# A change to a kernel

A Trainium2 kernel in raw Bass. Each change is traced through the code before it is run; then its result is given, and at the end why.

## The inputs

From the reference program:

~~~python
D_MODEL = 1024
BATCH = 1
SEQ = 512
DEPTH = 2
CHUNK = 64
N_META = 16
PAD_FRONT = 128 - N_META
Q_BLOCK = 128
NORM_EPS = 1e-6
NEG_INF = -1e30
A_HEADS = 8
A_DIM = 64
IDX_HEADS = 8
IDX_DIM = 64
IDX_SCALE = (IDX_DIM ** -0.5) * (IDX_HEADS ** -0.5)
TOPK_MAX = 256
B_HEADS = 4
B_DK = 64
B_DV = 128
GLA_GATE_RANK = 16
GLA_TAU = 16.0
C_HEADS = 4
C_DK = 64
C_DV = 128
ROPE_BASE = 10000.0
D_HEADS = 8
D_DIM = 64
REL_BUCKETS = 32
REL_MAX_DIST = 128
SPLIT_AB = (A_HEADS * A_DIM, A_HEADS * A_DIM, A_HEADS * A_DIM, A_HEADS * A_DIM,
            IDX_HEADS * IDX_DIM, IDX_DIM, IDX_HEADS,
            B_HEADS * B_DK, B_HEADS * B_DK, B_HEADS * B_DV, B_HEADS * B_DV, GLA_GATE_RANK)
SPLIT_CD = (C_HEADS * C_DK, C_HEADS * C_DK, C_HEADS * C_DV, C_HEADS * C_DV,
            D_HEADS * D_DIM, D_HEADS * D_DIM, D_HEADS * D_DIM, D_HEADS * D_DIM)
W_AB = sum(SPLIT_AB)
W_CD = sum(SPLIT_CD)
MIX_AB = A_HEADS * A_DIM + B_HEADS * B_DV
N_EVEN = (DEPTH + 1) // 2
def setup_inputs(seed=0):
    out = dict(first_inputs(seed))
    for name, value in second_inputs(seed + 1).items():
        if name != "x":
            out[name + "_2"] = value
    return out
def setup_inputs(seed=0):
    import zlib
    import numpy as np
    out = dict(_drawn_inputs(seed))
    spreads = {}
    factors = {'rel_bias': 6.849,
     'a_q_a_norm_2': 8.0,
     'a_kv_a_norm_2': 6.006,
     'a_q_head_norm_2': 8.0,
     'a_k_head_norm_2': 8.0,
     'ffn2_norm_2': 8.0,
     'a_pool_scale_2': 7.666}
    for name, (base, spread) in spreads.items():
        noise = np.random.default_rng([zlib.crc32(name.encode()), seed]).standard_normal(out[name].shape)
        drawn = base * np.exp(spread * noise) if base else spread * noise
        out[name] = __import__('jax').numpy.asarray(drawn.astype(out[name].dtype))
    for name, factor in factors.items():
        out[name] = (out[name] * factor).astype(out[name].dtype)
    return out
~~~

## The kernel

This version passes the check below. Parts that the changes do not touch are left out, as marked.

~~~python
import numpy as np
import concourse.bass as bass
from concourse import mybir
from contextlib import ExitStack
F32 = mybir.dt.float32
F32R = mybir.dt.float32r
BF16 = mybir.dt.bfloat16
ALU = mybir.AluOpType
ACT = mybir.ActivationFunctionType
AX = mybir.AxisListType
P = 128
D = 1024
KT = D // P
SEQ = 512
META = 16
# ... lines 16 to 18 left out
NT = SEQ // P
# ... lines 20 to 30 left out
LH = 4
# ... lines 32 to 38 left out
QT, QN = KT // 2, SEQ // 2
# ... lines 40 to 45 left out
def shape_constants():
# ... lines 47 to 63 left out
    lg = np.log(1.0 - 2.0 ** (-5.0 - np.arange(LH)))
# ... lines 65 to 93 left out
def bucket_constants():
    rel = np.arange(BIAS_SPAN) - (T - 1)
    n = -rel
    ret = np.where(n < 0, 16, 0)
# ... lines 98 to 100 left out
    b = ret + np.where(n < 8, n, np.minimum(large, 15))
# ... lines 102 to 114 left out
        self.weight, self.rows, self.cols, self.evac, self.form, self.bank = weight, rows, cols, evac, form, bank
        self.kts = rows[1] // P
def weight_plan():
    blocks, first = [], {}
    def add(name, weight, layer, row0, nrows, col0, ncols, evac, form="F", bank=None):
        first[name] = len(blocks)
        for c in range(col0, col0 + ncols, BC):
            w = min(BC, col0 + ncols - c)
            n = (NT + (form == "T1")) if form[0] == "T" else -(-w // P) * (1 + (form == "H"))
            j = n * ((c - col0) // BC)
            blocks.append(Block((weight, layer), (row0, nrows), [(c, w, 0)], evac * n, form, bank[j:j + n] if bank else None))
    add("iq", "w_in_ab", 0, 0, D, 2048, 512, "A", "F", [0, 1, 2, 3])
    first["narrow"] = len(blocks)
    blocks.append(Block(("w_in_ab", 0), (0, D), [(2560, 64, 0), (2560, 64, 64), (4168, 16, 128), (4168, 16, 144), (2624, 8, 160)], "DD", "W", [0, 2]))
    add("bq", "w_in_ab", 0, 0, D, 2632, 256, "D", "W", [0, 2])
    add("bk", "w_in_ab", 0, 0, D, 2888, 256, "D", "W", [0, 2])
    add("bv", "w_in_ab", 0, 0, D, 3144, 512, "A", "T1", [0, 1, 2, 3, 0, 1, 2, 3, 0, 1])
    add("bg", "w_in_ab", 0, 0, D, 3656, 512, "D", "W", [2, 0, 2, 0])
# ... lines 133 to 139 stand in the diff
    add("ck", "w_in_cd", 0, 0, D, 256, 256, "D", "W", [2, 0])
    add("cv", "w_in_cd", 0, 0, D, 512, 512, "A", "T1", [2, 3, 0, 1, 2, 3, 0, 1, 2, 3])
    add("cg", "w_in_cd", 0, 0, D, 1024, 512, "D", "F", [0, 1, 2, 3])
    add("dk", "w_in_cd", 0, 0, D, 2048, 512, "D", "W", [0, 2, 4, 6])
    add("dq0", "w_in_cd", 0, 0, D, 1536, 256, "D", "F", [6, 7])
    add("dv0", "w_in_cd", 0, 0, D, 2560, 256, "A", "T1", [6, 7, 6, 7, 6])
# ... lines 146 to 151 left out
    first["second"] = len(blocks)
    def ffn(n, which, layer):
        first[f"ffn{n}"] = len(blocks)
# ... lines 155 to 166 left out
    first["mla_in"] = len(blocks)
# ... lines 168 to 184 left out
    for b in blocks:
        b.unit0 = unit
        for i, e in enumerate(b.evac):
# ... lines 188 to 192 left out
            taken = (bank, bank + 1) if b.form == "W" else (0, 1, 2) if b.form == "S" else (bank,)
# ... lines 194 to 201 left out
def evacs_before(b, engine):
    return sum(x[0] == engine for x in UNITS[:units_before(b)])
def bank_of(u):
    return UNITS[u][2]
LOW_BEFORE, HIGH_BEFORE, SEVENS = [0], [0], []
# ... lines 207 to 213 left out
def program(nc, inp, const_in, buckets_in, out, bias_line):
    ctx = ExitStack()
    sems = {}
    def S(name):
        if name not in sems:
            sems[name] = ctx.enter_context(nc.semaphore(name))
        return sems[name]
    ps = ctx.enter_context(nc.psum_tensor("ps", [P, 8, 512], F32))
# ... lines 222 to 228 left out
    XA, XB = 16512, 20736
# ... lines 230 to 238 left out
    ident = const("ident")
    xt = at("xt", S0, [P, NT, D])
# ... lines 241 to 248 left out
    agT = at("agT", 34096, [P, 4, T])
# ... lines 250 to 279 left out
    weighed = at("weighed", XA, [P, 512])
    factors = at("factors", XA + 512, [P, 512])
    bm = at("bm", 17536, [P, 2, T])
    mx = at("mx", 37552, [P, 2 + 2 * HEADS, 1])
    lg = at("lg", 41840, [P, 2, T])
    pt_first = at("pt_first", 42896, [P, 2, 5 * P])
    pt = at("pt", XB, [P, 4, 5 * P])
# ... lines 287 to 316 left out
    soft_square = at("soft_square", 51584, [P, 512])
# ... lines 318 to 325 left out
    GH = at("GH", GA + 40, [P, KT, SEQ], F32R)
    GL = at("GL", GB - 88, [P, KT, SEQ], F32R)
    both = at("both", 29744, [P, SEQ])
# ... lines 329 to 395 left out
    def load_block(sp, b):
        blk = BLOCKS[b]
        if b >= 2:
            sp.wait_ge(S("weights_low"), LOW_BEFORE[b - 1])
# ... lines 400 to 413 left out
    def seven_left(b, name, tile, extra):
# ... lines 415 to 417 left out
        return tile[:, b % 2, 0:QT, P:2 * P] if name == "S1" else extra[:, int(name[1]) - 2, :, :]
    def seven_both(name, k):
        if name[0] == "B":
            row, col = int(name[1]) - 1, int(name[2]) - 1
            c0 = (QT * row + k) * SEQ + QN * col
# ... lines 423 to 436 left out
    def seven_high(act, b):
# ... lines 438 to 440 left out
        for name in LEFT:
# ... lines 442 to 447 left out
            nc.scalar.activation(seven_left(b, name, wh, swh), seven_full(b, name), ACT.Copy).then_inc(S("weights_high"), 1)
    def seven_low(pool, b):
        for j, name in enumerate(LEFT):
            pool.wait_ge(S("weights_high"), HIGH_BEFORE[b] + j + 1)
            nc.gpsimd.tensor_tensor(seven_left(b, name, wl, swl), seven_full(b, name), seven_left(b, name, wh, swh).bitcast(F32),
                                    ALU.subtract).then_inc(S("weights_low"), 1)
# ... lines 454 to 460 stand in the diff
                pe.wait_ge(S("gate_copy"), 3 * n + ("S2", "S4", "S3").index(left) + 1)
            elif left == "A22":
                pe.wait_ge(S("gate_mid"), n + 1)
            if first and right[0] == "T":
                pe.wait_ge(S("formed_low"), 4 * f + T_ORDER.index(right) + 1)
            o = ps[:, ACCUMULATOR[j], :]
# ... lines 467 to 472 stand in the diff
                last.then_inc(S("unit_done"), 1)
            else:
                last.then_inc(S("gate_product"), 1)
    def seven_copy(act, b):
        n = SEVENS.index(b)
        for x, bank in enumerate((0, 1, 0)):
            act.wait_ge(S("gate_product"), 5 * n + x + 1)
            nc.scalar.activation(xs[x][:, :], ps[:, bank, :], ACT.Copy).then_inc(S("gate_copy"), 1)
    def seven_dve(dve, b, r):
        n, u = SEVENS.index(b), BLOCKS[b].unit0
        a, z = slice(0, QN), slice(QN, SEQ)
        add = lambda o, x, y: nc.vector.tensor_tensor(o, x, y, ALU.add)
# ... lines 485 to 499 left out
        nc.vector.tensor_tensor(sg[:, 0, z], ps[:, 1, a], r[:, z], ALU.mult).then_inc(S("evac_dve"), 1)
# ... lines 501 to 504 left out
        nc.vector.tensor_tensor(sg[:, 1, z], ps[:, 1, z], r[:, z], ALU.mult).then_inc(S("evac_dve"), 1)
# ... lines 506 to 509 left out
    def formed_sums_dve(dve, f, names):
# ... lines 511 to 513 left out
        for name in names:
            p0, p1, after = sums[name]
            dve.wait_ge(S("formed_base"), KT * f + (QT if name == "T1" else KT))
# ... lines 517 to 529 left out
    def split_high(act, b):
# ... lines 531 to 539 left out
        nc.scalar.activation(wh[:, b % 2, 0:k, 0:w], raw[:, b % 2, 0:k, 0:w], ACT.Copy).then_inc(S("weights_high"), 1)
    def split_first_high(act, h):
        ks = slice(4 * h, 4 * h + 4)
        act.wait_ge(S("raw_ready_0" if h else "raw_first"), 16)
        nc.scalar.activation(wh[:, 0, ks, :], raw[:, 0, ks, :], ACT.Copy).then_inc(S("weights_high" if h else "first_high"), 1)
    def split_low(pool, b):
# ... lines 546 to 549 left out
        if b:
            pool.wait_ge(S("weights_high"), HIGH_BEFORE[b + 1])
        k, w = BLOCKS[b].kts, blk_cols(b)
        for k0 in range(0, k, 2):
            if b == 0 and k0 % 4 == 0:
                pool.wait_ge(S("weights_high" if k0 else "first_high"), 1)
            ks = slice(k0, min(k, k0 + 2))
            nc.gpsimd.tensor_tensor(wl[:, b % 2, ks, 0:w], raw[:, b % 2, ks, 0:w], wh[:, b % 2, ks, 0:w].bitcast(F32), ALU.subtract).then_inc(S("weights_low"), 1)
    def wait_slot(pe, u):
        for v in UNITS[u][3]:
            e, n = UNITS[v][0:2]
            pe.wait_ge(S("evac_act" if e == "A" else "evac_dve"), n)
# ... lines 562 to 564 left out
        bank = bank_of(blk.unit0 + i)
# ... lines 566 to 583 left out
    def gemm_halves(pe, b, hi, lo, ready):
        blk = BLOCKS[b]
        pe.wait_ge(S("weights_low"), LOW_BEFORE[b + 1])
# ... lines 587 to 601 left out
    def unit_steps(pe, units, hi, lo):
        for b, i in units:
            wait_slot(pe, BLOCKS[b].unit0 + i)
            for k in range(BLOCKS[b].kts):
                if i == 0 and k % 2 == 0:
                    pe.wait_ge(S("weights_low"), low_count(b, k))
                gemm_k(pe, b, i, k, hi, lo)
                yield
    SUMS_AT = {"cd": (1, 3), "ffn0": (1, KT - 1)}
    def gemm(pe, b, hi, lo, ready=None, sums=None):
        blk = BLOCKS[b]
        for i in range(len(blk.evac)):
            wait_slot(pe, blk.unit0 + i)
            for k in range(blk.kts):
                if i == 0 and k % 2 == 0:
                    pe.wait_ge(S("weights_low"), low_count(b, k))
                if i == 0 and ready:
                    ready(k)
                gemm_k(pe, b, i, k, hi, lo)
                if sums and (i, k) == SUMS_AT.get(sums, (0, KT - 1)):
                    late_sum_pe(pe, sums)
# ... lines 623 to 632 left out
    def late_high(act, name, m):
# ... lines 634 to 638 left out
        else:
            act.wait_ge(S("evac_dve"), H_READY[name] + m + 1)
# ... lines 641 to 684 left out
    def late_sum_pe(pe, name):
# ... lines 686 to 697 left out
        last.then_inc(S("norm_summed"), 1)
    def late_root_act(act, name):
        i = tiles_before[name][0]
        act.wait_ge(S("norm_summed"), i + 1)
# ... lines 702 to 733 left out
    def lat_act(act, m):
        n = tiles_before["qlat"][1] + m
        act.wait_ge(S("evac_dve"), UNITS[BLOCKS[FIRST["mla_in"]].unit0 + LAT_UNIT[m]][1])
# ... lines 737 to 740 left out
    def lat_dve(dve, m):
# ... lines 742 to 746 left out
        acc = lat_squares[:, m // 3, :]
        if m in (0, 3):
            nc.vector.tensor_copy(acc, tmp[:, m % 2, 0:SEQ]).then_inc(S("square_added"), 1)
# ... lines 750 to 762 stand in the diff
            nc.scalar.activation(rl[:, which * NT:(which + 1) * NT], ps[:, 4, which * NT:(which + 1) * NT], ACT.Sqrt, scale=-1.0 / n,
                                 bias=EPS).then_inc(S("norm_root"), 1)
    def lat_scale_dve(dve):
# ... lines 766 to 770 left out
    def chain_of(*gens):
        for g in gens:
            yield from g
# ... lines 774 to 780 left out
    def tri_const(kind):
        return (lambda p_: const("chunk_tri")) if kind == "gla" else (lambda p_: const("decay", 256 * p_, 256))
# ... lines 783 to 811 left out
    class Soft:
        def __init__(self, tag, tiles, q, k, v, width, scale, bias, off, lg, pt, weighed, factors, mx, gate, tile0, meta, banks, fill=None, between=None,
                     gate_ready=None, spare=None, one_bank=False, negated=False, pairs=False):
# ... lines 815 to 833 left out
        def parts(self, i):
            return 1 if self.one_bank or self.width(self.steps[i][0]) <= 512 else 2
# ... lines 836 to 848 left out
    def soft_pe(pe, A, ready):
        tg = A.tag
        ready(pe)
        N = len(A.steps)
        def scores(i):
            t, h = A.steps[i]
# ... lines 855 to 865 left out
                                            start=True, stop=True)
                    if x == parts - 1:
                        last.then_inc(S(tg + "_scores"), 1)
        def turn(i):
# ... lines 870 to 875 stand in the diff
                pe.wait_ge(S(tg + "_weighed"), i // HEADS)
            if A.meta and i >= 1:
                pe.wait_ge(S(tg + "_meta_out"), i)
            if A.meta:
                last = nc.tensor.transpose(ps[0:META, A.meta_at, 0:n], A.lg[0:n, i % 2, 0:META], ident[0:n, 0:n])
            k0 = META if A.meta else 0
            for j in range(t):
                last = nc.tensor.transpose(ps[:, A.turn_at[i % len(A.turn_at)], j * P:j * P + n], A.lg[0:n, i % 2, k0 + j * P:k0 + (j + 1) * P], ident[0:n, 0:n])
            last.then_inc(S(tg + "_probs_turned"), 1)
        def values(i):
            t, h = A.steps[i]
            c0, n = token_tile(t)
            ti, p_ = i // HEADS, h // 2
            if i + 1 >= A.skip:
                pe.wait_ge(S(tg + "_turned_out"), i + 2 - A.skip)
            if A.meta:
# ... lines 892 to 894 left out
            kts = ([0] if A.meta else []) + list(range(1, t + 1))
            for x, kt in enumerate(kts):
# ... lines 897 to 902 left out
        def spread(ti):
# ... lines 904 to 906 left out
            if A.meta:
# ... lines 908 to 929 left out
    def soft_dve(dve, A, ready):
# ... lines 931 to 933 left out
        def logits(i):
# ... lines 935 to 942 left out
            if A.negated:
                nc.vector.tensor_tensor_reduce(out=A.lg[0:n, i % 2, 0:w], in0=A.flat(i)[0:n, 0:w], in1=b, scale=A.scale(t, n, h), scalar=BIG,
                                               op0=ALU.add, op1=ALU.min, accum_out=A.mx[0:n, i % 2, :]).then_inc(S(tg + "_logits"), 1)
# ... lines 946 to 952 left out
            nc.vector.tensor_reduce(A.mx[0:n, i % 2, :], A.lg[0:n, i % 2, 0:w], AX.X, ALU.max, negate=True).then_inc(S(tg + "_max"), 1)
# ... lines 954 to 960 left out
        def invert(ti):
# ... lines 962 to 965 left out
            nc.vector.tensor_copy(A.factors[0:n, :].rearrange("p (h e) -> p h e", h=HEADS), r.broadcast_to([n, HEADS, HD])).then_inc(S(tg + "_recip"), 1)
# ... lines 967 to 1009 left out
    def soft_act(act, A, ready):
# ... lines 1011 to 1013 left out
        def exps(i):
# ... lines 1015 to 1022 left out
            nc.scalar.activation(A.lg[0:n, i % 2, 0:w], A.lg[0:n, i % 2, 0:w], ACT.Exp, bias=A.mx[0:n, i % 2, :], scale=-1.0 if A.negated else 1.0,
                                 accum_out=A.mx[0:n, x, :]).then_inc(S(tg + "_exp"), 1)
# ... lines 1025 to 1047 left out
    def ffn_act(act, f):
# ... lines 1049 to 1051 left out
        for b0, t0, pairs in ffn_blocks(f):
            if BLOCKS[b0].form == "S":
                seven_copy(act, b0)
            for p_ in range(pairs):
# ... lines 1056 to 1058 left out
                for i in range(2):
                    act.wait_ge(S("evac_dve"), UNITS[u + i][1])
# ... lines 1061 to 1076 left out
    def ffn_dve(dve, f):
# ... lines 1078 to 1080 left out
        for b0, t0, pairs in ffn_blocks(f):
            for p_ in range(pairs):
# ... lines 1083 to 1089 left out
                else:
                    for i in range(2):
# ... lines 1092 to 1094 left out
                        nc.vector.tensor_tensor(sg[:, i, :], ps[:, bank_of(u + i), :], r, ALU.mult).then_inc(S("evac_dve"), 1)
# ... lines 1096 to 1099 left out
                for i in range(2):
                    dve.wait_ge(S("unit_done"), u + i + 3)
                    up = ps[:, bank_of(u + 2 + i), :]
                    nc.vector.tensor_tensor(up, up, r, ALU.mult).then_inc(S("evac_dve"), 1)
                    dve.wait_ge(S("evac_dve"), UNITS[u + 2 + i][1])
# ... lines 1105 to 1109 left out
            for m in range(KT):
# ... lines 1111 to 1117 left out
                nc.vector.scalar_tensor_tensor(out=H[:, m, META:T], in0=ps[:, bank_of(u), :], scalar=0.5, in1=H[:, m, META:T],
                                               op0=ALU.mult, op1=ALU.add).then_inc(S("evac_dve"), 1)
# ... lines 1120 to 1127 left out
    def ffn_pe(pe, f):
        n2, l2, g2, gl2 = (lambda m: NH2[:, m, :]), (lambda m: NL2[:, m, :]), (lambda m: GH[:, m, :]), (lambda m: GL[:, m, :])
        for b0, t0, pairs in ffn_blocks(f):
            first = t0 == 0
# ... lines 1132 to 1140 left out
            for q in range(D // BC):
                gemm(pe, b0 + 2 * pairs + q, g2, gl2, (lambda k: pe.wait_ge(S("hidden_low"), low0 + k + 1)) if q == 0 else None)
    M_IN, Q_UP, KV_UP, P_OUT, M_OUT, F1 = (FIRST[n] for n in ("mla_in", "q_up", "kv_up", "out_pool", "mla_out", "ffn1"))
# ... lines 1144 to 1149 left out
    def out_pool_dve(dve, u):
        b, x = out_pool[u]
        dve.wait_ge(S("unit_done"), BLOCKS[b].unit0 + x + 1)
        nc.vector.tensor_tensor(H[:, u, META:T], ps[:, bank_of(BLOCKS[b].unit0 + x), :], H[:, u, META:T], ALU.add).then_inc(S("evac_dve"), 1)
# ... lines 1154 to 1166 left out
    def second_sp(sp):
# ... lines 1168 to 1172 left out
        for b in range(FIRST["second"] + 2, len(BLOCKS)):
            load_block(sp, b)
            if b == M_IN:
                sp.wait_ge(S("evac_dve"), evacs_before(M_IN, "D") - KT)
# ... lines 1177 to 1184 left out
    def second_act(act):
# ... lines 1186 to 1211 left out
        def q_square(j):
            act.wait_ge(S("evac_act"), evacs_before(P_OUT, "A"))
# ... lines 1214 to 1228 left out
        act.wait_ge(S("evac_act"), evacs_before(Q_UP, "A"))
# ... lines 1230 to 1259 left out
        for q in range(4):
            for j in range(3):
                b = C_IN + 3 * q + j
                if j == 2:
                    for i in range(2):
                        act.wait_ge(S("evac_dve"), UNITS[BLOCKS[b].unit0 + i][1])
# ... lines 1266 to 1319 left out
    def pool_dve(dve, g):
        dve.wait_ge(S("evac_dve"), evacs_before(Q_UP, "D") - 3 + g)
# ... lines 1322 to 1341 left out
    def second_dve(dve):
# ... lines 1343 to 1345 left out
        def in_evict(x):
# ... lines 1347 to 1350 left out
            nc.vector.tensor_tensor(dst, ps[0:n, bank_of(u), :], rstd[0:n, 0:SEQ], ALU.mult).then_inc(S("evac_dve"), 1)
# ... lines 1352 to 1385 left out
        for q in range(4):
            for i in range(2):
# ... lines 1388 to 1391 left out
                nc.vector.tensor_tensor(gcb[:, i, :], ps[:, bank_of(u - 2), :], rsq[:, :], ALU.mult).then_inc(S("evac_dve"), 1)
            for i in range(2):
# ... lines 1394 to 1397 left out
                dve.wait_ge(S("evac_dve"), UNITS[u - 2][1])
                nc.vector.tensor_tensor(cu[:, i, 2:SEQ + 2], gcb[:, i, :], ps[:, bank_of(u), :], ALU.mult).then_inc(S("evac_dve"), 1)
                dve.wait_ge(S("evac_dve"), UNITS[u][1])
# ... lines 1401 to 1406 left out
            for i in range(2):
# ... lines 1408 to 1412 left out
                nc.vector.tensor_tensor(tmp[:, i, 0:SEQ], cy[:, i, :], ps[:, bank_of(u), :], ALU.mult).then_inc(S("evac_dve"), 1)
# ... lines 1414 to 1419 left out
            dve.wait_ge(S("out_turned"), g + 1)
            nc.vector.tensor_copy(xo[:, t, k0 * P:(k0 + 4) * P], ps[:, 4 + g % 4, :]).then_inc(S("out_copied"), 1)
    def second_pe(pe):
        ffn_pe(pe, 0)
# ... lines 1424 to 1435 stand in the diff
        for g in range(4):
            gemm(pe, KV_UP + g, kh_, kl_)
        pe.wait_ge(S("side_in"), 160)
        pe.wait_ge(S("pooled"), 4)
# ... lines 1440 to 1443 left out
        for g in range(3):
            gemm(pe, Q_UP + g, qh, ql)
        def heads_pe(n):
# ... lines 1447 to 1452 left out
            for g in range(2):
                for h in range(4):
                    last = nc.tensor.transpose(ps[0:MQK, 4 + 2 * (n % 2) + g, h * P:(h + 1) * P], x[:, 4 * g + h, :], ident)
                last.then_inc(S("head_turned"), 1)
        pool_steps = unit_steps(pe, out_pool, g2, gl2)
        def pool_unit():
            for _ in range(4):
                next(pool_steps)
# ... lines 1461 to 1463 left out
        pe.wait_ge(S("evac_act"), evacs_before(P_OUT, "A"))
# ... lines 1465 to 1479 left out
        pe.wait_ge(S("evac_dve"), evacs_before(M_OUT, "D"))
# ... lines 1481 to 1487 left out
        for b in range(CV_OUT, CV_OUT + 4):
            gemm(pe, b, g2, gl2, (lambda k: pe.wait_ge(S("conv_low"), k + 1)) if b == CV_OUT else None)
        ffn_pe(pe, 3)
        for g in range(2 * NT):
# ... lines 1492 to 1494 left out
            for k in range(4):
                if g < 2:
                    pe.wait_ge(S("evac_dve"), UNITS[len(UNITS) - KT + k0 + k][1])
                last = nc.tensor.transpose(ps[:, 4 + g % 4, k * P:(k + 1) * P], H[:, k0 + k, META + t * P:META + (t + 1) * P], ident)
            last.then_inc(S("out_turned"), 1)
    OG = FIRST["out_gla"]
    og = [(OG + q, i) for q in range(4) for i in range(2)]
    def steps_in(units):
        return sum(BLOCKS[b].kts for b, i in units)
    AV, AG = FIRST["av"], FIRST["ag"]
    av_units = [(AV + q, i) for q in range(2) for i in range(NT + 1)]
    ag = [(AG + q, i) for q in range(2) for i in range(2)]
# ... lines 1507 to 1517 left out
    def dsa_evict_dve(dve, n):
        b, x = dsa_units[n]
        u = BLOCKS[b].unit0 + x
        if b < OG:
            ab_dve(dve, b, x)
        else:
            j = 2 * (b - OG) + x
            dve.wait_ge(S("unit_done"), u + 1)
            nc.vector.tensor_tensor(halves(H[:, j, :], T), banks(bank_of(u), T), halves(H[:, j, :], T), ALU.add).then_inc(S("evac_dve"), 1)
    def dsa_evict_act(act, n):
        b, x = dsa_units[n]
        if x == 1 and b < OG:
            ab_act(act, b, 0)
            ab_act(act, b, 1)
            if b == OG - 1:
# ... lines 1533 to 1536 left out
    def dsa_between(eng, i):
        if eng is dve_e[0] and i <= LATE_ROUNDS:
            next(dsa.rounds, None)
        for n, end in enumerate(DSA_ENDS):
            if eng is act_e[0]:
                if end == i - 1:
                    dsa_evict_act(eng, n)
                if end == i - 2 and dsa_units[n] == (OG - 1, 1):
                    split_high(eng, OG + 1)
            elif end == i - 1:
                dsa_evict_dve(eng, n)
        if eng is dve_e[0] and i == 7:
            eng.wait_ge(S("unit_done"), BLOCKS[ag[-1][0]].unit0 + ag[-1][1] + 1)
            step(eng, nc.vector.memset(pt[:, :, 4 * P:5 * P], 0.0))
    dsa = Soft("dsa", [0, 1, 2, 3, 4],
# ... lines 1552 to 1558 stand in the diff
            pe_e[0].wait_ge(S("evac_dve"), evacs_before(FIRST["out_dsa"], "D"))
    def units_of(name):
        b = FIRST[name]
        n = {"aq": 2, "ak": 2, "av": 2, "ag": 2, "bv": 2, "bg": 2, "iq": 2}.get(name, 1)
        return [(b + q, i) for q in range(n) for i in range(len(BLOCKS[b].evac))]
    PAIRS = HEADS // 2
    def strip_of(h, at_, n, w):
        a = strip[0:n, h, T - 1 - at_:T - at_]
        return bass.AP(a.tensor, a.offset, [list(a.ap[0]), [-1, w]])
# ... lines 1568 to 1572 left out
        if t == 0:
            return strip_of(h, 400, n, w)
        dve.wait_ge(S("bias_masked"), i - HEADS + 1)
        return bm_of(i)[0:n, 0:w]
# ... lines 1577 to 1582 stand in the diff
        pe.wait_ge(S("evac_act"), evacs_before(FIRST["bv"], "A"))
        pe.wait_ge(S("evac_dve"), 1)
        for n in range(NT * PAIRS):
            j, p_ = n // PAIRS, n % PAIRS
# ... lines 1587 to 1595 left out
            next(steps)
            next(steps)
            if n == 0:
                pe.wait_ge(S("evac_dve"), 2)
                for j in range(NT):
                    last = nc.tensor.matmul(ps[:, 2, j * 8:(j + 1) * 8], baw[32:40, META + j * P:META + (j + 1) * P], ident[32:40, 32:40],
# ... lines 1602 to 1701 left out
    def ab_act(act, b, i):
# ... lines 1703 to 1716 left out
        elif name in ("ag", "bg"):
            g = {"ag": agT, "bg": bgT}[name][:, m, :]
            act.wait_ge(S("evac_dve"), UNITS[u][1])
# ... lines 1720 to 1722 left out
    def ab_dve(dve, b, i):
# ... lines 1724 to 1729 left out
        if name == "aq":
            c = slice(m % 2 * halfT, (m % 2 + 1) * halfT)
            nc.vector.scalar_tensor_tensor(out=aqT[:, m // 2, c], in0=ps[:, bank_of(u), 0:halfT], scalar=HD ** -0.5, in1=rstd[:, c],
                                           op0=ALU.mult, op1=ALU.mult).then_inc(S("evac_dve"), 1)
            return
        if name == "ak":
            c = slice(m % 2 * halfT, (m % 2 + 1) * halfT)
            nc.vector.tensor_tensor(akT[:, m // 2, c], ps[:, bank_of(u), 0:halfT], rstd[:, c], ALU.mult).then_inc(S("evac_dve"), 1)
# ... lines 1738 to 1740 left out
        nc.vector.scalar_tensor_tensor(out=halves(dst, T), in0=banks(bank_of(u), T, n), scalar=HD ** -0.5 if name == "bq" else 1.0,
                                       in1=halves(rstd[0:n, :], T), op0=ALU.mult, op1=ALU.mult).then_inc(S("evac_dve"), 1)
    def cd_name(b):
        return [n for n in ("cq", "ck", "cv", "cg", "dk", "dq0", "dv0", "dg0", "dq1", "dv1", "dg1", "out_ret") if FIRST[n] <= b][-1]
    def cd_act(act, b, i):
        name = cd_name(b)
        u = BLOCKS[b].unit0 + i
        if name in ("cv", "dv0", "dv1"):
# ... lines 1749 to 1751 left out
            dst, c0 = {"cv": (cv, BC * (b - FIRST["cv"])), "dv0": (dv, 0), "dv1": (dv, BC)}[name]
            nc.scalar.activation(dst[0:n, i, c0:c0 + BC], ps[0:n, bank_of(u), 0:BC], ACT.Copy, scale=rtok[0:n, i:i + 1]).then_inc(S("evac_act"), 1)
        elif name in ("cg", "dg0", "dg1"):
            g = cgT[:, 2 * (b - FIRST["cg"]) + i, :] if name == "cg" else dgT[:, 2 * int(name[-1]) + i, :]
            act.wait_ge(S("evac_dve"), UNITS[u][1])
# ... lines 1757 to 1759 left out
    def cd_dve(dve, b, i):
        name = cd_name(b)
        u = BLOCKS[b].unit0 + i
        if name in ("cv", "dv0", "dv1"):
            return
        dve.wait_ge(S("unit_done"), u + 1)
        if name == "out_ret":
            m = 2 * (b - FIRST["out_ret"]) + i
            nc.vector.tensor_tensor(H[:, m, META:T], ps[:, bank_of(u), :], H[:, m, META:T], ALU.add).then_inc(S("evac_dve"), 1)
        elif name in ("ck", "dk"):
            dst = {"ck": ckT, "dk": dkT}[name][:, 2 * (b - FIRST[name]) + i, :]
            nc.vector.scalar_tensor_tensor(out=halves(dst, T), in0=banks(bank_of(u), T), scalar=HD ** -0.5 if name == "ck" else 1.0,
                                           in1=halves(rstd[:, :], T), op0=ALU.mult, op1=ALU.mult).then_inc(S("evac_dve"), 1)
        else:
            dst, m = {"cq": (cqT, 0), "cg": (cgT, 2 * (b - FIRST["cg"])), "dq0": (dqT, 0), "dq1": (dqT, 2), "dg0": (dgT, 0), "dg1": (dgT, 2)}[name]
            nc.vector.scalar_tensor_tensor(out=dst[:, m + i, :], in0=ps[:, bank_of(u), :], scalar=HD ** -0.5 if name in ("dq0", "dq1") else 1.0,
                                           in1=rstd[:, META:T], op0=ALU.mult, op1=ALU.mult).then_inc(S("evac_dve"), 1)
    C0 = FIRST["cq"]
# ... lines 1778 to 1784 stand in the diff
        return (SB_FILL[f - 1][1] if f else []) + SB_FILL[f][0]
    def rotate_pe(pe):
        pe.wait_ge(S("evac_dve"), evacs_before(FIRST["cv"], "D"))
# ... lines 1788 to 1818 left out
    class Linear:
        def __init__(self, tag, q_state, q_in, k_in, kf, kh, v, mask, decay, state, att, ob, stat, gate, tile0, prefix, center, zeta, off, junk, fill, act_unit, dve_unit, ksteps=None):
# ... lines 1821 to 1824 left out
            self.ksteps = [steps_in(x) for x in fill] if ksteps is None else ksteps
            self.first = 0 if prefix else 2
# ... lines 1827 to 1829 left out
    def chunks_of(i):
        return 1 if LSTEPS[i][0] in (0, NT) else 2
    def states_after(i):
        return sum(chunks_of(x) for x in range(i + 1))
# ... lines 1834 to 1840 stand in the diff
        for t in range(NT + 1):
            c0, n = token_tile(t)
            if t >= 4:
                for _ in range(fill):
                    next(steps)
                pe.wait_ge(S(L.tag + "_keys_out"), t - 3)
            for p_ in range(2):
                last = nc.tensor.transpose(ps[0:n, 4 + t % 4, p_ * P:(p_ + 1) * P], L.kf[:, p_, c0:c0 + n], ident)
# ... lines 1849 to 1860 left out
    def lin_turn(pe, L, t):
        n = token_tile(t)[1]
        k = t - L.tiles_off
        pe.wait_ge(S(L.tag + "_normed"), k + 1)
        if k:
            pe.wait_ge(S(L.tag + "_gated"), k)
# ... lines 1867 to 1874 stand in the diff
            c0, n = token_tile(t)
            k = i - L.first
            if k >= 0:
                if k:
# ... lines 1879 to 1889 left out
            else:
                for ci in range(chunks_of(i)):
                    last = nc.tensor.matmul(ps[:, 2 + 3 * ci, 0:256], L.kh[ci * CH:(ci + 1) * CH, t, p_ * P:(p_ + 1) * P],
                                            L.v[ci * CH:(ci + 1) * CH, t, p_ * 256:(p_ + 1) * 256], start=True, stop=True)
# ... lines 1894 to 1906 stand in the diff
                lin_turn(pe, L, t - 1)
            pe.wait_ge(S(tg + "_att_out"), k + 1)
            if k:
                pe.wait_ge(S(tg + "_out_read"), k)
# ... lines 1911 to 1936 left out
    def lin_dve(dve, L, also=None):
# ... lines 1938 to 1959 left out
        for i in range(L.first, NL_):
# ... lines 1961 to 1971 left out
            if p_ == 1 and L.center:
                dve.wait_ge(S(tg + "_out_read"), i - L.first + 1)
# ... lines 1974 to 1978 left out
    def lin_act(act, L):
        tg = L.tag
        for i in range(L.first, NL_):
# ... lines 1982 to 1987 left out
            act.wait_ge(S(tg + "_out"), i - L.first + 1)
# ... lines 1989 to 1994 left out
            if p_ == 1:
                if k >= 1:
                    lin_high(act, L, t - 1)
                act.wait_ge(S(tg + "_out_read"), i - L.first + 1)
# ... lines 1999 to 2015 left out
    def sb_pe(pe, steps):
# ... lines 2017 to 2092 left out
        for f in range(PHASES):
# ... lines 2094 to 2102 left out
            first, second = steps_in(SB_FILL[f][0]), steps_in(SB_FILL[f][1])
            sooner, between = SB_SOONER.get(f, (0, 0))
# ... lines 2105 to 2113 left out
    SB_SOONER = {0: (3, 3), 2: (0, 4), 4: (0, 3)}
# ... lines 2115 to 2156 left out
                gate_mul(dve, "ret", NT - ret.tiles_off, ps[:, 5, :], ret.gate, NT, ret.off)
# ... lines 2158 to 2173 left out
                    gate_low(dve, "ret", NT - ret.tiles_off, ret.tile0, NT, ret.off)
# ... lines 2175 to 2234 left out
    def out_tail_dve(dve, b0, wide, after):
        for m in range(KT):
# ... lines 2237 to 2242 left out
            ins.then_inc(S("evac_dve"), 1)
# ... lines 2244 to 2255 left out
    def _(sp):
# ... lines 2257 to 2260 left out
        for t in range(NT):
            sp.dma_start(xt[:, t, :], inp["x"][0, t * P:(t + 1) * P, :]).then_inc(S(f"x_in_{t}"), 16)
# ... lines 2263 to 2286 left out
    def _(pool):
        for b in range(OG + 1):
            split_low(pool, b)
        for i in range(HEADS, 5 * HEADS):
# ... lines 2291 to 2299 left out
            if i == 3 * HEADS:
                pool.wait_ge(S("unit_done"), units_before(OG))
# ... lines 2302 to 2308 left out
    def _(act):
# ... lines 2310 to 2370 left out
    def _(dve):
# ... lines 2372 to 2376 left out
        nc.vector.tensor_copy(H[:, :, 0:META], ps[:, 4, 0:KT * META].rearrange("p (k n) -> p k n", k=KT)).then_inc(S("h_done"), 1)
        for t in range(NT):
            dve.wait_ge(S("turned_in"), 2 * t + 2)
            nc.vector.tensor_copy(H[:, 0:4, META + t * P:META + (t + 1) * P], ps[:, 4 + (2 * t + 1) % 4, :].rearrange("p (k n) -> p k n", k=4)).then_inc(S("h_done"), 1)
# ... lines 2381 to 2383 left out
        nc.vector.tensor_copy(H[:, 4:8, META + t * P:META + (t + 1) * P], ps[:, 4 + (2 * t + 2) % 4, :].rearrange("p (k n) -> p k n", k=4)).then_inc(S("h_done"), 1)
# ... lines 2385 to 2397 left out
        for n, _ in enumerate(topk_steps(dve, (0, 1))):
# ... lines 2399 to 2412 left out
        for _ in range(2 * TOPK // 8 - 2 * len(gla.ksteps) - LATE_ROUNDS):
# ... lines 2414 to 2422 left out
        for b in range(C0, FIRST["dq0"]):
# ... lines 2424 to 2427 left out
            for i in range(len(BLOCKS[b].evac)):
                cd_dve(dve, b, i)
        lin_dve(dve, ret)
# ... lines 2431 to 2434 left out
    def _(pe):
        pe_e[0] = pe
        n1, l1 = (lambda m: NH1[:, m, :]), (lambda m: NL1[:, m, :])
        nx, lx = (lambda m: NH1[:, m, META:T]), (lambda m: NL1[:, m, META:T])
        pe.wait_ge(S("const_in"), 32)
        for k in range(KT):
            last = nc.tensor.transpose(ps[:, 4, k * META:(k + 1) * META], xm[:, k * P:(k + 1) * P], ident[0:META, 0:META])
        last.then_inc(S("turned_in"), 1)
        for g in range(2 * NT):
# ... lines 2444 to 2451 left out
            for k in range(4):
                last = nc.tensor.transpose(ps[:, 4 + (g + 1) % 4, k * P:(k + 1) * P], xt[:, t, (k0 + k) * P:(k0 + k + 1) * P], ident)
            last.then_inc(S("turned_in"), 1)
        pe.wait_ge(S("rows_in"), 16 * len(ROWS))
        nc.tensor.transpose(ps[:, 0, 0:NROWS], rows[:, :], ident[0:NROWS, 0:NROWS]).then_inc(S("gain_turned"), 1)
        pe.wait_ge(S("bias_in"), 32)
        pe.wait_ge(S("h_done"), NT)
# ... lines 2459 to 2464 stand in the diff
            for b in range(2):
                for k in ks:
                    if k % 2 == 0:
                        pe.wait_ge(S("weights_low"), low_count(b, k))
                    ready(k)
                    for i in range(2):
                        gemm_k(pe, b, i, k, nx, lx)
        late_sum_pe(pe, "ab")
        gemm(pe, FIRST["narrow"], n1, l1)
        pe.wait_ge(S("bias_rows"), 2)
        pe.wait_ge(S("norm_root"), roots_before["ab"] + 1)
        index_pe(pe, unit_steps(pe, bq + bk, n1, l1))
        for b in range(FIRST["bv"], FIRST["aq"]):
            if b == FIRST["bv"] + 1:
                pe.wait_ge(S("gla_scaled"), 1)
                steps = unit_steps(pe, [(b, i) for i in range(NT + 1)], n1, l1)
                keys_pe(pe, gla, steps, KT)
                for _ in steps:
# ... lines 2483 to 2492 stand in the diff
            next(dense)
        lin_turn(pe, gla, NT)
        for _ in range(steps_in(av_units[NT + 1:])):
            next(dense)
        pe.wait_ge(S("gla_gated"), NT + 1)
        pe.wait_ge(S("evac_act"), evacs_before(FIRST["ag"], "A"))
        def dsa_fill(i):
            if i == 6:
                pe.wait_ge(S("gla_mix_low"), NT + 1)
            for _ in range(DSA_KSTEPS[i]):
                next(dense)
        dsa.fill = dsa_fill
        soft_pe(pe, dsa, lambda e: None)
        gemm_halves(pe, OG + 4, lambda m: MH[:, m, :], lambda m: ML[:, m, :], lambda e, h: e.wait_ge(S("dsa_mix_low"), NT + 1 if h else 3))
        for b in range(OG + 5, OG + 8):
            gemm(pe, b, lambda m: MH[:, m, :], lambda m: ML[:, m, :])
        n1, l1 = (lambda m: NH1[:, m, :]), (lambda m: NL1[:, m, :])
        nx, lx = (lambda m: NH1[:, m, META:T]), (lambda m: NL1[:, m, META:T])
        for b in range(C0, FIRST["dq0"]):
# ... lines 2512 to 2514 left out
            elif b == FIRST["cg"]:
                pe.wait_ge(S("rotary_done"), 4)
                steps = unit_steps(pe, [(b, i) for i in range(2)], nx, lx)
                keys_pe(pe, ret, steps, 4)
                for _ in steps:
                    pass
                continue
            elif b == FIRST["dk"] + 1:
                pe.wait_ge(S("ret_keys_out"), NT + 1)
            hi, lo = (nx, lx) if BLOCKS[b].form == "F" else (n1, l1)
            gemm(pe, b, hi, lo, late_ready(pe, "cd") if b == C0 else None, "cd" if b == C0 else None)
# ... lines 2526 to 2532 stand in the diff
        pe.wait_ge(S("mask_in"), 1)
        sb_pe(pe, chain_of(unit_steps(pe, dg0 + dq1, nx, lx), unit_steps(pe, dv1, n1, l1), unit_steps(pe, dg1, nx, lx),
                           ret_mixed(unit_steps(pe, oret, lambda m: MHr[:, m, :], lambda m: MLr[:, m, :]))))
        for b in range(C_OUT, C_OUT + 4):
            gemm(pe, b, lambda m: MHs[:, m, :], lambda m: MLs[:, m, 0:SEQ], (lambda k: pe.wait_ge(S("sb_mix_low"), k + 1)) if b == C_OUT else None)
        second_pe(pe)
    return ctx
def kernel(**inputs):
# ... lines 2541 to 2553 left out
    with program(nc, inp, [inp[f"const{i}"] for i in range(4)], inp["buckets"], out, bias_line):
        pass
    r = run(nc, [arrays], core_ids=[0])
    return r.results[0]["out_0"]
~~~

## The check

Each version is built for the chip and then run in the instruction-level simulator with its race detector on. The run must end, and the outputs must be finite and agree with the reference within bounds. A version can fail by a data race, a semaphore race, a deadlock, NaN or inf, wrong values, a read of memory that it has not written, or a refusal by the build. The simulator fills memory that was never written with NaN and refuses most reads of bytes that still belong to an earlier tile.

## Change 1, to the kernel above

~~~diff
--- before.py
+++ after.py
@@ -133,7 +133,7 @@
     add("aq", "w_in_ab", 0, 0, D, 0, 512, "D", "H", [6, 7] * 4)
     add("ak", "w_in_ab", 0, 0, D, 512, 512, "D", "H", [6, 7] * 4)
     add("av", "w_in_ab", 0, 0, D, 1024, 512, "A", "T1", [6, 7, 0, 1, 6, 7, 0, 1, 6, 7])
-    add("ag", "w_in_ab", 0, 0, D, 1536, 512, "D", "W", [5, 5, 5, 5])
+    add("ag", "w_in_ab", 0, 0, D, 1536, 512, "D", "W", [5, 2, 5, 2])
     add("out_gla", "w_out_ab", 0, D // 2, D // 2, 0, D, "D", "W", [5] * 8)
     add("out_dsa", "w_out_ab", 0, 0, D // 2, 0, D, "D", "W", [0, 5, 2, 0, 4, 6, 0, 2])
     add("cq", "w_in_cd", 0, 0, D, 0, 256, "D", "F", [0, 1])
@@ -454,7 +454,7 @@
     def seven_pe(pe, b, f, first):
         u, n = BLOCKS[b].unit0, SEVENS.index(b)
         for j, (left, right) in enumerate(zip(LEFT, RIGHT)):
-            pe.wait_ge(S("weights_low"), LOW_BEFORE[b] + j + 1)
+            pe.wait_ge(S("weights_high"), HIGH_BEFORE[b] + j + 1)
             if left == "A11":
                 wait_slot(pe, u)
             elif left in ("S2", "S4", "S3"):
@@ -467,6 +467,8 @@
             for k in range(QT):
                 nc.tensor.matmul(o.rearrange("p (a b) -> p a b", a=2) if right[0] == "B" else o, seven_left(b, left, wh, swh)[:, k, :], seven_both(right, k),
                                  start=left in ("A11", "S1", "A12") and k == 0, stop=False, skip_group_check=True)
+            pe.wait_ge(S("weights_low"), LOW_BEFORE[b] + j + 1)
+            for k in range(QT):
                 last = nc.tensor.matmul(o[:, 0:QN], seven_left(b, left, wl, swl)[:, k, :], seven_high_part(right, k),
                                         start=False, stop=k == QT - 1, skip_group_check=True)
             if left in ("A12", "A22"):
@@ -750,13 +752,17 @@
         else:
             dve.wait_ge(S("square_added"), n)
             nc.vector.tensor_tensor(acc, acc, tmp[:, m % 2, 0:SEQ], ALU.add).then_inc(S("square_added"), 1)
-    def lat_sum_pe(pe):
+    def lat_sum_pe(pe, steps):
+        next(steps)
         pe.wait_ge(S("square_added"), tiles_before["kvlat"][1] + 2)
         for which in range(2):
             for t in range(NT):
                 last = nc.tensor.matmul(ps[:, 4, which * NT + t:which * NT + t + 1], lat_squares[:, which, t * P:(t + 1) * P], const("minus_one", 0, 1),
                                         start=True, stop=True)
-            last.then_inc(S("norm_summed"), 1)
+                if t == NT - 1:
+                    last.then_inc(S("norm_summed"), 1)
+                if t % 2:
+                    next(steps)
     def lat_root_act(act):
         act.wait_ge(S("norm_summed"), tiles_before["kvlat"][0] + 1)
         for which, n in ((0, 3 * P), (1, 2 * P)):
@@ -870,6 +876,8 @@
             t, h = A.steps[i]
             c0, n = token_tile(t)
             pe.wait_ge(S(tg + "_exp"), i + 1)
+            if A.meta and i == A.skip:
+                pe.wait_ge(S("evac_dve"), evacs_before(OG, "D"))
             if i >= len(A.turn_at) + A.skip:
                 pe.wait_ge(S(tg + "_turned_out"), i + 1 - len(A.turn_at) - A.skip)
             if i % HEADS == 2 and i > HEADS:
@@ -1424,12 +1432,14 @@
         n2, l2, g2, gl2 = (lambda m: NH2[:, m, :]), (lambda m: NL2[:, m, :]), (lambda m: GH[:, m, :]), (lambda m: GL[:, m, :])
         for b in range(M_IN, M_IN + 4):
             gemm(pe, b, n2, l2, late_ready(pe, "mla") if b == M_IN else None, "mla" if b == M_IN else None)
-        lat_sum_pe(pe)
+        steps = unit_steps(pe, [(M_IN + 4, i) for i in range(2)], n2, l2)
+        lat_sum_pe(pe, steps)
         pe.wait_ge(S("evac_dve"), UNITS[BLOCKS[M_IN].unit0 + 3][1])
         for t in range(NT):
             last = nc.tensor.transpose(ps[:, 5, t * ROPE:(t + 1) * ROPE], kr[:, t * P:(t + 1) * P], ident[0:ROPE, 0:ROPE])
         last.then_inc(S("kr_turned"), 1)
-        gemm(pe, M_IN + 4, n2, l2)
+        for _ in steps:
+            pass
         qh, ql = (lambda m: lath[:, m, :]), (lambda m: latl[:, m, :])
         kh_, kl_ = (lambda m: lath[:, 3 + m, :]), (lambda m: latl[:, 3 + m, :])
         pe.wait_ge(S("norm_low"), tiles_before["kvlat"][1] + 2)
@@ -1552,7 +1562,7 @@
                lambda h, c0, n: aqT[(h % 2) * HD:(h % 2) * HD + HD, h // 2, c0:c0 + n],
                lambda h, c0, n: akT[(h % 2) * HD:(h % 2) * HD + HD, h // 2, c0:c0 + n],
                lambda kt, h: av[:, kt, h * HD:(h + 1) * HD],
-               lambda t: META + P * t, lambda t, n, h: -1.0, None, 0, lg, pt, weighed, factors, mx, agT, 0, True, ((0, 5), (2, 7), 3, (4, 4)),
+               lambda t: META + P * t, lambda t, n, h: -1.0, None, 0, lg, pt, weighed, factors, mx, agT, 0, True, ((0, 5), (2, 3), 7, (4, 4)),
                None, dsa_between, lambda e: e.wait_ge(S("gate_silu"), 8), lambda i: dsa_spare(i), negated=True, pairs=True)
     def dsa_spare(i):
         if i == 4 * HEADS:
@@ -1577,6 +1587,7 @@
     dsa.bias = dsa_bias
     halfT = T // 2
     bq, bk, aq, ak = (units_of(n) for n in ("bq", "bk", "aq", "ak"))
+    GLA_EARLY = 5
     GLA_KSTEPS = [14, 14, 14, 14, 12, 12, 12, 12, 12, 12]
     GLA_FILL = [[x for n, x in enumerate(aq + ak) if sum(GLA_KSTEPS[:i]) < 8 * (n + 1) <= sum(GLA_KSTEPS[:i + 1])] for i in range(len(GLA_KSTEPS))]
     def index_pe(pe, steps):
@@ -1778,7 +1789,8 @@
     C_OUT = FIRST["out_sb"]
     dq0, dv0, dg0, dq1, dv1, dg1 = (units_of(n) for n in ("dq0", "dv0", "dg0", "dq1", "dv1", "dg1"))
     oret = [(FIRST["out_ret"] + q, i) for q in range(4) for i in range(2)]
-    RET_FILL = [[dq0[0]], [dq0[1]], [dv0[0]], [dv0[1]], [dv0[2]], [dv0[3]], [dv0[4]], []]
+    RET_KSTEPS = [0, 0, 8, 8, 8, 7, 7, 6, 6, 6]
+    RET_FILL = [[x for n, x in enumerate(dq0 + dv0) if sum(RET_KSTEPS[:i]) < 8 * (n + 1) <= sum(RET_KSTEPS[:i + 1])] for i in range(len(RET_KSTEPS))]
     SB_FILL = [([dg0[0]], [dg0[1]]), ([dq1[0], dq1[1]], []), ([], [dv1[0]]), (dv1[1:4], [dv1[4]]),
                ([], [dg1[0]]), ([dg1[1], oret[0]], [oret[1]]), ([oret[2]], [oret[3]]), (oret[4:6], oret[6:8])]
     def sb_between(f):
@@ -1834,7 +1846,7 @@
     def state_of(i, ci):
         return states_after(i - 1) + 1 if ci else states_after(i - 2)
     ret = Linear("ret", cqx, cqT, ckT, ckT, kh1, cv, tri_const("ret"), lambda p_, c: const("chunk_decay", p_, 1), state1, att1, ob1, stat1, cgT,
-                 0, False, True, True, META, soft_square, [[], []] + RET_FILL, cd_act, cd_dve)
+                 0, False, True, True, META, soft_square, RET_FILL, cd_act, cd_dve, RET_KSTEPS)
     gla = Linear("gla", bqT, bqT, bkT, e3, kh, bv, tri_const("gla"), lambda p_, c: dec[:, p_, c:c + 1], state, att, ob, stat, bgT,
                  4, True, False, False, 0, junk, GLA_FILL, ab_act, ab_dve, GLA_KSTEPS)
     def keys_pe(pe, L, steps, fill):
@@ -1867,8 +1879,10 @@
         for q in range(4):
             last = nc.tensor.transpose(ps[:, 5, q * P:q * P + n], L.ob[0:n, t % 2, q * P:(q + 1) * P], ident[0:n, 0:n])
         last.then_inc(S(L.tag + "_turned"), 1)
-    def lin_pe(pe, L, steps):
+    def lin_pe(pe, L, steps, taken=(0,), between=()):
         tg = L.tag
+        ksteps = list(L.ksteps)
+        ksteps[L.first] -= sum(taken) + sum(between)
         pe.wait_ge(S(tg + "_keys_out"), NT + 1)
         def begin(i):
             t, p_ = LSTEPS[i]
@@ -1894,13 +1908,15 @@
             last.then_inc(S(tg + "_contrib"), 1)
         for i in range(L.first + 1):
             begin(i)
+            for _ in range(between[i] if i < len(between) else 0):
+                next(steps)
         for i in range(L.first, NL_):
             t, p_ = LSTEPS[i]
             c0, n = token_tile(t)
             k = i - L.first
             if i + 1 < NL_:
                 begin(i + 1)
-            for _ in range(L.ksteps[i]):
+            for _ in range(ksteps[i]):
                 next(steps)
             if p_ and t - L.tiles_off >= 1:
                 pe.wait_ge(S(tg + "_state"), states_after(min(i + 1, NL_ - 1)))
@@ -2459,6 +2475,8 @@
         pe.wait_ge(S("h_done_act"), NT - 1)
         nc.tensor.matmul(ps[0:HEADS, 5, :], rb[:, :], onehot[:, 0:512], start=True, stop=True)
         nc.tensor.matmul(ps[0:HEADS, 6, 0:BIAS_SPAN - 512], rb[:, :], onehot[:, 512:BIAS_SPAN], start=True, stop=True).then_inc(S("bias_line_ps"), 1)
+        for n in range(2):
+            nc.tensor.matmul(ps[:, 3, :], ident, xt[:, n, 0:512], start=True, stop=True)
         pe.wait_ge(S("gain_done"), 1)
         ready = late_ready(pe, "ab")
         for ks in (range(0, 4), range(4, KT)):
@@ -2483,10 +2501,13 @@
                     pass
                 continue
             gemm(pe, b, n1, l1)
+        steps = unit_steps(pe, aq + ak, n1, l1)
+        for _ in range(GLA_EARLY):
+            next(steps)
         pe.wait_ge(S("gla_scaled"), 3)
         pe.wait_ge(S("evac_act"), evacs_before(FIRST["bg"], "A"))
         pe.wait_ge(S("evac_dve"), evacs_before(FIRST["aq"], "D"))
-        lin_pe(pe, gla, unit_steps(pe, aq + ak, n1, l1))
+        lin_pe(pe, gla, steps, [GLA_EARLY])
         dense = chain_of(unit_steps(pe, av_units + ag, n1, l1),
                          unit_steps(pe, og, lambda m: MH[:, 4 + m, :], lambda m: ML[:, 4 + m, :]))
         for _ in range(steps_in(av_units[:NT + 1])):
@@ -2526,7 +2547,7 @@
         pe.wait_ge(S("rotary_done"), 5)
         pe.wait_ge(S("evac_act"), evacs_before(FIRST["dv0"], "A"))
         pe.wait_ge(S("evac_dve"), evacs_before(FIRST["dq0"], "D"))
-        lin_pe(pe, ret, chain_of(unit_steps(pe, dq0, nx, lx), unit_steps(pe, dv0, n1, l1)))
+        lin_pe(pe, ret, chain_of(unit_steps(pe, dq0, nx, lx), unit_steps(pe, dv0, n1, l1)), between=(2, 2))
         def ret_mixed(gen):
             pe.wait_ge(S("ret_mix_low"), NT)
             yield from gen
~~~

### Trace

1. Hunks in order.
 - `ag` banks go from [5,5,5,5] to [5,2,5,2]; form W takes a pair, so 5/6 and 2/3.
 - `seven_pe` waits `weights_high` before the high products, then `weights_low` before a separate loop of low products.
 - `lat_sum_pe` takes a `steps` generator over block M_IN+4 and pulls from it; `norm_summed` rides on t == NT-1.
 - Soft `turn` gains a wait on `evac_dve` at `i == A.skip`.
 - `second_pe` builds those steps and drains the rest after the `kr` transposes.
 - dsa banks go from (2,7),3 to (2,3),7.
 - `GLA_EARLY = 5`, `RET_KSTEPS` and a computed `RET_FILL` appear; `ret` receives both.
 - `lin_pe` gains `taken` and `between`.
 - Two matmuls read `xt` into PSUM bank 3.
 - Five gla steps run before the gla waits; ret passes `between=(2, 2)`.

2. `seven_pe`. Does the high loop read a written operand? `seven_high` writes `seven_left(b, name, wh, swh)` for each name in LEFT and increments `weights_high` once, and `seven_low` itself waits `HIGH_BEFORE[b] + j + 1` for the same tile. So the new count names exactly high tile j. The low tile is read only after `LOW_BEFORE[b] + j + 1`. Start occurs on the high product at k == 0, the first write of the group; stop is on the last low product, and `last` is that instruction, so `unit_done` and `gate_product` still fire after all reads. The order of additions changes, which is only fp32 rounding.

3. `lat_sum_pe`. M_IN+4 has two units; KT = 8 gives 16 yields. One pull comes first, then pulls at t = 1 and 3 for each `which`: 5 in all, leaving 11 for the final loop. The yield after the 16th step is consumed by that loop. `norm_summed` still counts once per `which`, on the t = 3 matmul. The open group interleaves with bank 4 sums, so bank 4 must not be that unit's bank. The bank list for M_IN+4 is left out. The old code ran `gemm(pe, M_IN + 4, ...)` with only `wait_slot` after the sums and transposes, while ACT still had bank 4 to read for its roots.

4. Could the first pull deadlock? It waits `weights_low` for M_IN+4 before `norm_summed` is given. If ACT split that block only after `lat_root_act`, a cycle would exist. The order in `second_act` is left out, so nothing printed shows that cycle.

5. dsa banks. The meta bank (`A.meta_at`) moves to 7. Its last user before dsa is the final av unit: the list [6,7,0,1,6,7,0,1,6,7] ends on 7, and `pe.wait_ge(S("evac_act"), evacs_before(FIRST["ag"], "A"))` before `soft_pe` drains it. out_gla takes 5/6 only. out_dsa reaches 6/7 in block OG+6, after `dsa_mix_low` has reached NT+1.

6. Turn banks 2/3 against ag in 2/3. For t = 0 the loop `for j in range(t)` is empty, so banks 2/3 are first written by dsa at i = 8. The new wait sits at `A.skip`, whose value is left out; it could be 8 or 9, since `values` waits for `i + 2 - A.skip`, which fits step i = 8 at 9. If it is 9, is turn(8) bare? Turn(8) waits `dsa_exp` of 9, hence DVE's logits of step 8. DVE's `dsa_between` at i = 7 already waits for `unit_done` of ag's last unit, and evictions run at `end == i - 1`. The ends themselves are left out, but evictions by i = 6 precede logits(8). The wait needs only evictions before OG, all ag or earlier, so it does not ask for later PE work as printed.

7. ag entering banks 2/3. gla's contributions use `2 + 3 * ci`, i.e. 2 and 5. `gla_gated` NT+1 is awaited before `soft_pe`. Where ag's steps begin, av is complete (50 minus 5, then the remaining units are pulled), so ag comes only in dsa's fill, after that wait. Closed.

8. ret counts. `RET_KSTEPS` sums to 56; dq0 + dv0 is 7 units of 8, also 56. Cumulative sums 0,0,8,16,24,31,38,44,50,56 put unit ends at steps 2,3,4,6,7,8,9, each unit once. `ksteps[2]` becomes 8 - 4 = 4, with 2 + 2 pulled after begin(0) and begin(1). At i = 4, dv0[0] needs bank 6 from dq0[0], evicted in step 2. At i = 7, dv0[3] needs bank 7 from dv0[1], evicted in step 6: a lag of one. At i = 8, dv0[4] needs dv0[2], evicted in step 7. Does a lag of one stall? gla already runs tighter: with 14 steps each, unit 3 starts in step 1 and needs unit 1, evicted in that same step. ACT needs PE only up to earlier steps. The early pulls follow the `ret_keys_out` NT+1 wait, so the key banks 6/7 are drained.

9. gla early. `ksteps[0]` is 14 - 5 = 9, so the total of 128 is kept. The five steps write bank 6 before `lin_pe` waits `gla_keys_out`. `keys_pe` put t = 2 into bank 4 + 2 = 6, and the only earlier keys wait is `t - 3` = 1 at t = 4. Is the read of bank 6 ordered otherwise? Between lies the bg gemm on banks [2,0,2,0]: its later units wait through `wait_slot` for DVE's evictions of bg's first units, and bg unit 1 waits for all bv evictions on ACT. Whichever engine copies the keys, a copy placed ahead of those evictions in its program is ordered. The placement is left out. The aq operands `n1`, `l1` were already read by bv and bg.

10. Bank 3 matmuls. `ident` and `xt` are both F32, [128,128] against [128,512]: one full bank, legal. `xt` rows were transposed earlier on PE after their loads, so the bytes are written. Bank 3's next writer is iq's fourth unit on the same engine, starting afresh; the Trainium skill's PSUM page says PSUM writes from matmuls land in issue order. Nobody reads the product. One doubt: a tile overlapping `xt` at S0 written after `turned_in` alone would race with this late read. The overlapping tiles are left out, so it stays unproved.

11. Weighing. No printed line yields a certain fault: the counts balance, and the bank swaps carry waits. The riskiest accesses are the early aq products in bank 6, closed by the bg gemm's `wait_slot` on bv and bg evictions if the key copies precede them, and then the late `xt` read. If either fails it would be as a data race. The forecast is a pass.

Verdict before the run: it passes the check (chance of passing: 63 in 100).

### Result

The version passed the check. It also gave the right result on a Trainium2 chip.

## Why change 1 passed

A near version failed with a data race:

~~~text
PsumBankConflict: PSUM bank conflict (core 0): PE WRITE(ps) and the earlier DVE READ(ps) both use PSUM bank 7, partitions 0-31, and nothing orders them: the earlier instruction is DVE instruction #8 and engine PE is only synchronized with DVE instructions through #7.
Prior Instruction I-5340 : DVE TensorCopy wait:S[turned_in]>=8 out=[dt.float32@H_49_set+400:[[4224, 128], [528, 4], [1, 128]]] in=[dt.float32@ps_set+3584:[[4096, 128], [1, 512]]]  update:S[h_done]++1
[cut]
~~~

From that version to this one:

~~~diff
--- before.py
+++ after.py
@@ -760,7 +760,8 @@
                 last = nc.tensor.matmul(ps[:, 4, which * NT + t:which * NT + t + 1], lat_squares[:, which, t * P:(t + 1) * P], const("minus_one", 0, 1),
                                         start=True, stop=True)
+                if t == NT - 1:
+                    last.then_inc(S("norm_summed"), 1)
                 if t % 2:
                     next(steps)
-            last.then_inc(S("norm_summed"), 1)
     def lat_root_act(act):
         act.wait_ge(S("norm_summed"), tiles_before["kvlat"][0] + 1)
@@ -2475,6 +2476,6 @@
         nc.tensor.matmul(ps[0:HEADS, 5, :], rb[:, :], onehot[:, 0:512], start=True, stop=True)
         nc.tensor.matmul(ps[0:HEADS, 6, 0:BIAS_SPAN - 512], rb[:, :], onehot[:, 512:BIAS_SPAN], start=True, stop=True).then_inc(S("bias_line_ps"), 1)
-        for n in range(3):
-            nc.tensor.matmul(ps[:, 7, :], ident, xt[:, n, 0:512], start=True, stop=True)
+        for n in range(2):
+            nc.tensor.matmul(ps[:, 3, :], ident, xt[:, n, 0:512], start=True, stop=True)
         pe.wait_ge(S("gain_done"), 1)
         ready = late_ready(pe, "ab")
~~~

The easiest place to break is the pair of added matmuls, which PE issues while start-up copies may still be draining PSUM. At that point PE has `pe.wait_ge(S("h_done"), NT)`, i.e. 4, and `h_done_act` at NT-1. DVE's first four `h_done` increments are the META copy and t = 0, 1, 2. The t = 3 copy is the fifth, so it is not covered.

That copy reads bank 4 + 7 % 4 = 7. The message agrees: wait `turned_in` >= 8, H offset 16 + 3·128 = 400, PSUM offset 3584 = 7·512, with PE synchronized only through DVE #7. The near version wrote `ps[:, 7, :]`, hence the conflict.

The passing line writes `ps[:, 3, :]`. The printed start-up transposes use banks 4 to 7 and the gain transpose bank 0, so no copy is draining bank 3. Its next printed writer is iq's fourth unit, also on PE, and matmuls write in issue order.

The rule comes from the message and the PSUM page: two engines on one bank and quadrant need an order. The other differing hunk puts `norm_summed` on the same matmul, `last`, either way; by itself it was not run.

The trace in hindsight. Step 10 decided the new access, but only by half. It closed the later writer of bank 3 and that the `xt` bytes are written, left open a later overwrite of `xt`, and did not ask which earlier DVE or ACT copies still read the chosen bank. That is the risk the near run shows.

Step 7 is false in "50 minus 5": av has 10 units of 8 steps, 80 in all, pulled as 40 and 40. Its conclusion stands.

Steps 3, 4, 6, 9 and 10 rested on left-out lines: M_IN+4's bank, the order in `second_act`, `A.skip` and the dsa ends, the key copies, the tiles over `xt`. The pass settles these for the simulator, and the chip run gave the right result. The recounts in steps 3, 8 and 9 hold.

To carry over. When matmuls are added at a point guarded by a counted wait, count which PSUM copies that wait leaves outstanding, and check that the chosen bank is none of theirs as well as who writes it next.
